# A change to a kernel

A Trainium2 kernel in Tile. Each change is traced through the code before it is run; then its result is given, and at the end why.

## The inputs

From the reference program:

~~~python
D_MODEL = 1024
BATCH = 1
SEQ = 1024
DEPTH = 1
N_HEADS_DIFF = 8
HEAD_DIM_DIFF = 64
V_DIM_DIFF = 2 * HEAD_DIM_DIFF
Q_BLOCK = 128
N_HEADS_GLA = 4
KEY_DIM_GLA = D_MODEL // 2 // N_HEADS_GLA
VAL_DIM_GLA = D_MODEL // N_HEADS_GLA
GLA_RANK = 16
GLA_TAU = 16.0
GLA_CHUNK = 64
N_GROUPS = 4
EXPERTS_PER_GROUP = 8
N_EXPERTS = N_GROUPS * EXPERTS_PER_GROUP
TOP_K_IN_GROUP = 2
D_EXPERT = D_MODEL // 2
MOE_BLOCK = 128
LN_EPS = 1e-5
DEEPNORM_ALPHA = (2.0 * DEPTH) ** 0.25
DEEPNORM_BETA = (8.0 * DEPTH) ** -0.25
W_QA = N_HEADS_DIFF * 2 * HEAD_DIM_DIFF
W_KA = N_HEADS_DIFF * 2 * HEAD_DIM_DIFF
W_VA = N_HEADS_DIFF * V_DIM_DIFF
W_QB = N_HEADS_GLA * KEY_DIM_GLA
W_KB = N_HEADS_GLA * KEY_DIM_GLA
W_VB = N_HEADS_GLA * VAL_DIM_GLA
W_GB = N_HEADS_GLA * VAL_DIM_GLA
W_AB = GLA_RANK
W_GATES = 2 * D_MODEL
IN_WIDTHS = (W_QA, W_KA, W_VA, W_QB, W_KB, W_VB, W_GB, W_AB, W_GATES)
D_IN = W_QA + W_KA + W_VA + W_QB + W_KB + W_VB + W_GB + W_AB + W_GATES
~~~

The reference program's inputs, by name, type and shape:

~~~text
x: float32 [1, 1024, 1024]
c: float32 [1, 1024]
w_ada: float32 [1, 1024, 6144]
b_ada: float32 [1, 6144]
w_in: float32 [1, 1024, 8208]
b_gates: float32 [1, 2048]
w_alpha: float32 [1, 16, 512]
b_alpha: float32 [1, 512]
lambda_q1: float32 [1, 64]
lambda_k1: float32 [1, 64]
lambda_q2: float32 [1, 64]
lambda_k2: float32 [1, 64]
diff_norm_g: float32 [1, 128]
gla_norm_g: float32 [1, 256]
w_branch_a: float32 [1, 1024, 1024]
w_branch_b: float32 [1, 1024, 1024]
w_out: float32 [1, 1024, 1024]
ln1_g: float32 [1, 1024]
ln1_b: float32 [1, 1024]
w_router_g: float32 [1, 1024, 4]
b_router_g: float32 [1, 4]
w_router_e: float32 [1, 1024, 32]
b_router_e: float32 [1, 32]
w_gate_e: float32 [1, 32, 1024, 512]
w_up_e: float32 [1, 32, 1024, 512]
w_down_e: float32 [1, 32, 512, 1024]
ln2_g: float32 [1, 1024]
ln2_b: float32 [1, 1024]
~~~

## The kernel

This version passes the check below. Parts that the changes do not touch are left out, as marked.

~~~python
from contextlib import ExitStack
import numpy as np
import concourse.bass as bass
import concourse.tile as tile
from concourse import mybir
from concourse.masks import make_identity
F32 = mybir.dt.float32
F32R = mybir.dt.float32r
BF = mybir.dt.bfloat16
I32 = mybir.dt.int32
U32 = mybir.dt.uint32
AF = mybir.ActivationFunctionType
ALU = mybir.AluOpType
AX = mybir.AxisListType
PSUM = bass.MemoryType.PSUM
# ... lines 16 to 18 left out
NF, N256, N192, N128, N64 = 1, 4, 6, 8, 19
NS = 32 - NF
# ... lines 21 to 27 left out
END = place_rows(NS)[0]
NU = -(-END // 128)
NOV = 24
NRAW = 8
def bcast(ap1, n=128):
    return bass.AP(tensor=ap1.tensor, offset=ap1.offset, ap=[[0, n]] + [list(x) for x in ap1.ap])
def rstd(nc, pool, src, mhalf, name):
    st = pool.tile([128, 2, 6], F32, tag="st_bn", name=f"st_{name}")
# ... lines 36 to 40 left out
    rs = pool.tile([128, 1], F32, tag="st_rs", name=f"rs_{name}")
    nc.gpsimd.tensor_tensor(rs, mv[:, 1:2], mhalf, op=ALU.pow)
    return mv[:, 0:1], rs
def standardize(nc, pool, src, dst, mhalf, name, act=False):
    mu, rs = rstd(nc, pool, src, mhalf, name)
# ... lines 46 to 51 left out
        nc.vector.tensor_scalar(dst, src, mu, rs, op0=ALU.subtract, op1=ALU.mult)
class Moe:
    def __init__(self, tc, ctx, early, cst, wr, br, rows):
        self.tc, self.nc, self.cst = tc, tc.nc, cst
        self.x1 = {}
        nc = tc.nc
        dram = ctx.enter_context(tc.tile_pool(name="moe_dram", bufs=1, space=DRAM))
        self.u2d = dram.tile([1024, 1024], F32, name="u2d")
        self.yd = dram.tile([(NU + NOV) * 128, 1024], F32, name="yd")
        keep = ctx.enter_context(tc.tile_pool(name="moe_keep", bufs=1, reuse_waits="tile"))
        self.keep = keep
        early = early.enter_context(tc.tile_pool(name="moe_early", bufs=1, reuse_waits="tile"))
        self.wts = keep.tile([128, 8, 2], F32, name="wts")
        self.posi = keep.tile([128, 8, 2], I32, name="posi")
        self.idx = keep.tile([128, NU + NOV], I32, name="idx")
        self.eidi = keep.tile([1, 32], I32, name="eidi")
        self.ovei = keep.tile([1, NOV], I32, name="ovei")
        self.novi = keep.tile([1, 1], I32, name="novi")
        self.o1 = keep.tile([128, 8, 32], F32, name="o1")
        self.o2 = keep.tile([128, 8, 32], F32, name="o2")
        self.rank = keep.tile([128, 8, 32], F32, name="rank")
        self.cnt = keep.tile([128, 32], F32, name="cnt")
        nc.gpsimd.memset(self.cnt, 0.0)
        self.idxf = keep.tile([128, NF], F32, name="idxf")
        nc.gpsimd.memset(self.idxf, 0.0)
        self.xw = keep.tile([128, 8, 5], F32, name="xw")
        self.wrs = early.tile([128, 8, 36], F32, name="wrs"); nc.scalar.dma_start(self.wrs, wr)
        self.brs = early.tile([128, 36], F32, name="brs"); nc.scalar.dma_start(self.brs, bcast(br))
        iota = lambda t, pat, base, cm: nc.gpsimd.iota(t, pattern=pat, base=base, channel_multiplier=cm,
                                                       allow_small_or_imprecise_dtypes=True)
        self.ii = keep.tile([128, 128], F32, name="ii"); iota(self.ii, [[1, 128]], 0, 0)
        self.tri = early.tile([128, 128], BF, name="tri")
        nc.gpsimd.memset(self.tri, 1.0)
        nc.gpsimd.affine_select(self.tri, self.tri, pattern=[[1, 128]], base=0, channel_multiplier=-1,
                                compare_op=ALU.is_gt, fill=0.0)
        self.onesb = early.tile([128, 128], BF, name="onesb"); nc.gpsimd.memset(self.onesb, 1.0)
        self.tokid = keep.tile([128, 8], F32, name="tokid"); iota(self.tokid, [[128, 8]], 0, 1)
        self.dg = keep.tile([128, 4], F32, name="dg"); iota(self.dg, [[-1, 4]], 4, 0)
        self.de = keep.tile([128, 32], F32, name="de"); iota(self.de, [[-1, 32]], 32, 0)
        self.th8 = keep.tile([128, 8], F32, name="th8"); iota(self.th8, [[128, 8]], 0, 0)
        self.on32 = keep.tile([128, 32], F32, name="on32"); nc.gpsimd.memset(self.on32, 1.0)
# ... lines 93 to 102 left out
    def route(self, i0, i1, lgt, pr, pps):
        nc = self.nc
        V = nc.vector
# ... lines 106 to 123 left out
        L = lgt[:, w]
        go = t(4, "go")
        gm = firstmax(L[:, :, 0:4], 4, self.dg, "g", go)
        V.tensor_scalar(go, go, 1.0, 1e30, op0=ALU.subtract, op1=ALU.mult)
# ... lines 128 to 135 left out
        V.tensor_tensor(A, o1, o2, op=ALU.add)
        pA = pps.tile([128, n + 1, 32], F32, tag="tr", name=f"pA{i0}")
# ... lines 138 to 148 left out
        V = nc.vector
        pf = pps.tile([128, NF], F32, tag="tr", name=f"pf{i0}")
# ... lines 151 to 159 left out
        V.tensor_tensor(self.idxf, pf, self.idxf, op=ALU.add)
# ... lines 161 to 164 left out
        V = nc.vector
# ... lines 166 to 170 left out
        V.scalar_tensor_tensor(gs, ed, 1.0, gs, op0=ALU.add, op1=ALU.mult)
        V.reciprocal(self.wts[:, :, 0], gs)
        V.tensor_tensor(self.wts[:, :, 1], self.wts[:, :, 0], ed, op=ALU.mult)
    def place(self, p1, pr, pps):
        nc = self.nc
        V = nc.vector
# ... lines 177 to 180 left out
            r = pr.tile([128, n], dt, tag="hL" if n <= 512 else "xL", name=name, bufs=2 if n <= 512 else 3)
# ... lines 182 to 184 left out
        V.scalar_tensor_tensor(key, cnt, 32.0, self.de, op0=ALU.mult, op1=ALU.add)
        ks = key[:, NF:32]
        big = t([128, NS, NS], "bigc")
        V.tensor_tensor(big, ks.unsqueeze(1).to_broadcast([128, NS, NS]), ks.unsqueeze(2).to_broadcast([128, NS, NS]), op=ALU.is_gt)
        er = t([128, NS], "er")
        V.tensor_reduce(er, big, axis=AX.X, op=ALU.add)
        eqc = t([128, NS, NS], "eqc")
        iN = ii[:, 0:NS]
        V.tensor_tensor(eqc, er.unsqueeze(1).to_broadcast([128, NS, NS]),
                        iN.unsqueeze(2).to_broadcast([128, NS, NS]), op=ALU.is_equal)
        V.tensor_tensor(eqc, eqc, iN.unsqueeze(1).to_broadcast([128, NS, NS]), op=ALU.mult)
        eid = t([128, NS], "eid")
        V.tensor_reduce(eid, eqc, axis=AX.X, op=ALU.add)
# ... lines 198 to 202 left out
        g, d = t([128, NS], "g"), t([128, NS], "d")
# ... lines 204 to 211 left out
        V.tensor_tensor(ex, cnt, cap, op=ALU.subtract)
# ... lines 213 to 216 left out
        V.tensor_reduce(nov, exm, axis=AX.X, op=ALU.add)
        ovc = t([128, 32], "ovc")
        V.tensor_tensor_scan(ovc, self.on32, nov, 0.0, op0=ALU.mult, op1=ALU.add)
        ob = t([128, 32], "ob")
        V.tensor_tensor(ob, ovc, nov, op=ALU.subtract)
        V.tensor_scalar(ob, ob, 128.0, float(NU * 128), op0=ALU.mult, op1=ALU.add)
        V.tensor_tensor(ob, ob, cap, op=ALU.subtract)
        V.tensor_tensor(ob, ob, base, op=ALU.subtract)
        P_ = t([128, 8, 32], "P_")
        b8 = lambda a: a.unsqueeze(1).to_broadcast([128, 8, 32])
        V.tensor_tensor(P_, self.rank, b8(cap), op=ALU.is_ge)
        V.tensor_tensor(P_, P_, b8(ob), op=ALU.mult)
        V.tensor_tensor(P_, P_, self.rank, op=ALU.add)
        V.tensor_tensor(P_, P_, b8(base), op=ALU.add)
        pos = t([128, 8, 2], "pos")
        pm = t([128, 8, 32], "pm")
        for j, o in enumerate((self.o1, self.o2)):
            V.tensor_tensor(pm, P_, o, op=ALU.mult)
            V.tensor_reduce(pos[:, :, j], pm, axis=AX.X, op=ALU.add)
        V.tensor_copy(self.posi, pos)
        blk, off = t([128, 8, 2], "blk", I32), t([128, 8, 2], "off", I32)
        V.tensor_scalar(blk, self.posi, 7, None, op0=ALU.logical_shift_right)
        V.tensor_scalar(off, self.posi, 127, None, op0=ALU.bitwise_and)
# ... lines 240 to 242 left out
        W = NU + NOV
# ... lines 244 to 248 left out
        ptb = pps.tile([128, W], F32, tag="tr", name="ptb")
# ... lines 250 to 253 left out
            for q in range(8):
                nc.tensor.matmul(ptb, oh[:, q, :], rb[:, 8 * h + q, :], start=h + q == 0, stop=h + q == 8)
        V.tensor_copy(self.idx[:, NF:], ptb[:, NF:])
        V.tensor_copy(self.novi, ovc[0:1, 31:32])
        ovx = t([128, NOV, 32], "ovx")
        V.tensor_tensor(ovx, ovc.unsqueeze(1).to_broadcast([128, NOV, 32]),
                        ii[:, 0:NOV].unsqueeze(2).to_broadcast([128, NOV, 32]), op=ALU.is_le)
        ove = t([128, NOV], "ove")
        V.tensor_reduce(ove, ovx, axis=AX.X, op=ALU.add)
        V.tensor_scalar(ove, ove, 31.0, None, op0=ALU.min)
        V.tensor_copy(self.ovei, ove[0:1, :])
    def experts(self, wg, wu, wd, g2d, out, ln2_g, ln2_b, x1d):
        tc, nc = self.tc, self.nc
# ... lines 267 to 273 stand in the diff
        n_raw = 0
        phl = wx.enter_context(tc.tile_pool(name="hl", bufs=3, reuse_waits="tile", side="right"))
        def load(e, which, nm, pool=None, halves=(0, 1), fixed={}):
            src, n = ((wg, 512), (wu, 512), (wd, 1024))[which]
            res = []
            for q in halves:
                nonlocal n_raw
                if q in fixed:
                    raw = fixed[q]
                else:
                    tag, n_raw = "raw" if pool else f"raw{n_raw % NRAW}", n_raw + 1
                    raw = (pool or praw).tile([128, 2048], F32, tag=tag, name=f"raw{nm}_{which}{q}")
                s = src[e:e + 1] if isinstance(e, int) else src[bass.DynSlice(e, 1)]
                nc.sync.dma_start(raw, s[:, q].rearrange("o p n -> p (o n)"))
                res.append((raw, n))
            return res
        def split(half, pool=None):
            raw, n = half
            H = (pool or phl).tile([128, 2048], F32R, tag="wH", name="wH")
            L = (pool or phl).tile([128, 2048], F32R, tag="wL", name="wL")
            for g in range(2):
                s = slice(g * 1024, (g + 1) * 1024)
                S.copy(H[:, s], raw[:, s])
                V.tensor_tensor(L[:, s], raw[:, s], H[:, s].bitcast(F32), op=ALU.subtract)
            return [(H[:, k * n:(k + 1) * n], L[:, k * n:(k + 1) * n]) for k in range(2048 // n)]
        sp = [phl.tile([128, 2048], F32, tag=t, name=f"rawf0s{j}") for j, t in enumerate(("wL", "wH"))]
# ... lines 300 to 306 stand in the diff
        ptr = wp.enter_context(tc.tile_pool(name="ptr", bufs=2, space=PSUM, reuse_waits="tile"))
        g2 = pc.tile([128, 1024], F32, name="g2")
        g2h = pc.tile([128, 512], F32, name="g2h")
        g2q = pc.tile([128, 256], F32, name="g2q")
        def g2_loads():
            nc.gpsimd.dma_start(g2, bcast(g2d))
            for c in range(2):
                nc.gpsimd.dma_start(g2h[c * 64:c * 64 + 64], bcast(g2d[c * 512:c * 512 + 512], 64))
            for c in range(4):
                nc.gpsimd.dma_start(g2q[c * 32:c * 32 + 32], bcast(g2d[c * 256:c * 256 + 256], 32))
        def gather(ixcol, nm):
            xg = px.tile([128, 1024], F32, tag="xg", name=f"xg{nm}")
            self.last_gather = nc.gpsimd.indirect_dma_start(out=xg, out_offset=None, in_=u2d,
                                         in_offset=bass.IndirectOffsetOnAxis(ap=ixcol, axis=0),
                                         bounds_check=1023, oob_is_err=False)
            return xg
        def x_T(xg, nm):
# ... lines 324 to 330 stand in the diff
                xg = gather(idx[:, u:u + 1] if isinstance(u, int) else u, f"u{u}" if isinstance(u, int) else "ov")
            H = px.tile([128, 8, 128], F32R, tag="xH", name="xH", bufs=3)
            L = px.tile([128, 8, 128], F32R, tag="xL", name="xL", bufs=3)
            for s, pt in x_T(xg, f"u{u}" if isinstance(u, int) else "ov"):
# ... lines 335 to 344 stand in the diff
        def x_pair(u):
            xg = gather(idx[:, u:u + 1], f"u{u}")
            T = [px.tile([128, 8, 128], F32R, tag=t, name="x2", bufs=3) for t in ("xH", "xL")]
            for s, pt in x_T(xg, f"u{u}"):
                for j in range(2):
                    p = pt[:, :, j * 64:j * 64 + 64]
                    S.copy(T[j][:, s, 0:64], p)
                    V.tensor_tensor(T[j][:, s, 64:128], p, T[j][:, s, 0:64].bitcast(F32), op=ALU.subtract)
# ... lines 353 to 427 stand in the diff
                p = pgu.tile([128, 512], F32, tag="gu", name="pf")
                for q, (r, n) in enumerate(raws[m_]):
# ... lines 430 to 546 stand in the diff
                units.append((p0, m))
                p0, n = p0 + m, n - m
            def xs():
                res = []
                for p, m in units:
                    u = p // 128
                    if m == 128:
                        res.append(x_hl(u))
                        continue
                    if u not in TX:
# ... lines 557 to 612 stand in the diff
        wo_ = ExitStack()
        prov = wo_.enter_context(tc.tile_pool(name="rawov", bufs=2, reuse_waits="tile"))
        n_ov = nc.values_load(self.novi[0:1, 0:1], min_val=0, max_val=NOV)
        with tc.For_i(0, n_ov, 1) as it:
# ... lines 617 to 624 stand in the diff
        pf = fin.enter_context(tc.tile_pool(name="fin", bufs=4, reuse_waits="tile"))
        ys = {}
        def y_rows(i):
            ys[i] = []
            for j in range(2):
                y = pf.tile([128, 1024], F32, tag=f"y{j}", name=f"y{j}_{i}", bufs=6)
                nc.gpsimd.indirect_dma_start(out=y, out_offset=None, in_=yd,
                                             in_offset=bass.IndirectOffsetOnAxis(ap=self.posi[:, i, j:j + 1], axis=0),
                                             bounds_check=(NU + NOV) * 128 - 1, oob_is_err=False)
                ys[i].append(y)
        pf2 = fin.enter_context(tc.tile_pool(name="finp", bufs=4, space=PSUM, reuse_waits="tile"))
        order = (4, 5, 6, 7, 0, 1, 2, 3)
        for n, i in enumerate(order):
            for m in order[n:n + 4] if n == 0 else order[n + 3:n + 4]:
                y_rows(m)
            y0, y1 = ys[i]
            ps = pf2.tile([128, 1024], F32, tag="ps", name=f"fs{i}")
            sm = pf.tile([128, 4], F32, tag="sm", name=f"sm{i}")
            terms = [(dg[0][:, i, :], y0), (dg[1][:, i, :], y1)]
            if i > 3:
                terms.insert(0, (ident, xts[i]))
            for k, (w, y) in enumerate(terms):
                for c in range(2):
                    s = slice(c * 512, c * 512 + 512)
                    MM(ps[:, s], w, y[:, s], start=k == 0, stop=y is y1)
            if i > 3:
                S.activation(y0, ps, AF.Identity, accum_out=sm[:, 0:1])
            else:
                V.scalar_tensor_tensor(y0, ps, 1.0, xts[i], op0=ALU.mult, op1=ALU.add, accum_out=sm[:, 0:1])
# ... lines 654 to 657 left out
            V.scalar_tensor_tensor(y0, y0, sm[:, 0:1], lg, op0=ALU.add, op1=ALU.mult)
            V.scalar_tensor_tensor(y1, y0, sm[:, 2:3], lb, op0=ALU.mult, op1=ALU.add)
            nc.sync.dma_start(out[i * 128:(i + 1) * 128, :], y1)
        fin.close()
        wx.close()
KP = 0
FMAX = 3.4028234663852886e38
def mixer(tc, A, cst, x1d, rowsd, moe, keep):
    nc = tc.nc
    V, S, PE, G = nc.vector, nc.scalar, nc.tensor, nc.gpsimd
    MM = PE.matmul
    ident, mhalf = cst["ident"], cst["mhalf"]
    mctx = ExitStack()
    dram = mctx.enter_context(tc.tile_pool(name="mx_dram", bufs=1, space=DRAM))
# ... lines 672 to 679 left out
    ps_pj = mctx.enter_context(tc.tile_pool(name="ps_pj", bufs=2, space=PSUM, reuse_waits="tile"))
    ps_sc = mctx.enter_context(tc.tile_pool(name="ps_sc", bufs=2, space=PSUM, reuse_waits="tile"))
    ps_tr = mctx.enter_context(tc.tile_pool(name="ps_tr", bufs=1, space=PSUM, reuse_waits="tile"))
    ps_pv = mctx.enter_context(tc.tile_pool(name="ps_pv", bufs=1, space=PSUM, reuse_waits="tile"))
    pc = mctx.enter_context(tc.tile_pool(name="mxc", bufs=1, reuse_waits="tile"))
# ... lines 685 to 691 left out
    V.tensor_scalar(cond, cond, 1.0, None, op0=ALU.add)
    V.reciprocal(cond, cond)
    V.tensor_tensor(cond, cond, cc, op=ALU.mult)
    pw = mctx.enter_context(tc.tile_pool(name="pw", bufs=3, reuse_waits="tile"))
    uctx = ExitStack()
    up = uctx.enter_context(tc.tile_pool(name="uT", bufs=1, reuse_waits="tile", side="right"))
    uH = [up.tile([128, 1024], F32R, name=f"uH{k}") for k in range(8)]
    uL = [up.tile([128, 1024], F32R, name=f"uL{k}") for k in range(8)]
    def split(raw, H, L):
        S.copy(H, raw)
        V.tensor_tensor(L, raw, H.bitcast(F32), op=ALU.subtract)
    wlast = [None]
    def wchunk(src, nm):
        raw = pw.tile([128, 8, 128], F32, tag="wr", name=f"wr_{nm}", bufs=3)
        wlast[0] = nc.sync.dma_start(raw, src)
        H = pw.tile([128, 8, 128], F32R, tag="wH", name=f"wH_{nm}", bufs=2)
        L = pw.tile([128, 8, 128], F32R, tag="wL", name=f"wL_{nm}", bufs=2)
        split(raw, H, L)
        return H, L
    def projT(ps, w, half):
        H, L = w
# ... lines 713 to 717 left out
    st = ExitStack()
    pa = st.enter_context(tc.tile_pool(name="start", bufs=2, reuse_waits="tile"))
    p1 = st.enter_context(tc.tile_pool(name="start1", bufs=1, reuse_waits="tile"))
    xs, was = [], []
# ... lines 722 to 740 left out
        raw = pw.tile([128, 512], F32, tag="wr", name=f"wvr{c}_{k}", bufs=3)
# ... lines 742 to 748 left out
    def v_evac(ps, c, i):
# ... lines 750 to 755 left out
        H = pa.tile([128, 512], F32R, tag="veH", name=f"veH{c}_{i}")
        L = pa.tile([128, 512], F32R, tag="veL", name=f"veL{c}_{i}")
        split(ps, H, L)
        for T, D in ((H, vdH), (L, vdL)):
# ... lines 760 to 785 left out
    def u_cols(k):
# ... lines 787 to 798 left out
        for h in range(2):
            pt = ps_tr.tile([128, 512], F32, tag="tr", name=f"ptx{k}_{h}")
# ... lines 801 to 828 left out
    ls = pc.tile([128, 2], F32, name="ls")
    V.tensor_reduce(ls, lpr, axis=AX.X, op=ALU.add)
# ... lines 831 to 833 left out
    V.tensor_scalar(lam, lam, 0.2, None, op0=ALU.add)
    lab = pc.tile([128, 1], F32, name="lab")
    V.tensor_scalar(lab, lam, -1.0, None, op0=ALU.mult)
    V.tensor_tensor(lab, lab, lam, op=ALU.max)
    V.tensor_scalar(lab, lab, 1.0, None, op0=ALU.max)
    V.tensor_scalar(lab.bitcast(U32), lab.bitcast(U32), 0x7F800000, None, op0=ALU.bitwise_and)
# ... lines 840 to 846 left out
    V.tensor_scalar(sthr, sig, FMAX, sig, op0=ALU.mult, op1=ALU.mult)
    seps = pc.tile([128, 1], F32, name="seps")
    V.tensor_scalar(seps, sig, EPS, sig, op0=ALU.mult, op1=ALU.mult)
    V.tensor_scalar(dgc, dgc, 0.8, None, op0=ALU.mult)
# ... lines 851 to 854 left out
        ps = ps_pj.tile([128, 512], F32, tag="pj", name=f"v0_{i}")
# ... lines 856 to 873 left out
    pq = gl.enter_context(tc.tile_pool(name="qk", bufs=2, reuse_waits="tile"))
    at = ExitStack()
    pb = at.enter_context(tc.tile_pool(name="att", bufs=2, reuse_waits="tile"))
    p1 = at.enter_context(tc.tile_pool(name="att1", bufs=1, reuse_waits="tile"))
    def gates(n):
        w = wchunk(A["wgt"][n], f"g{n}")
        for half in range(2):
# ... lines 881 to 888 left out
        for half in range(2):
# ... lines 890 to 900 left out
        for half in range(2):
# ... lines 902 to 915 left out
        for half in range(2):
# ... lines 917 to 920 left out
        for half in range(2):
# ... lines 922 to 925 left out
    def head(h, B, SQ, SK, kL):
# ... lines 927 to 931 left out
        for P in range(4):
# ... lines 933 to 957 left out
            nk = 2 * P + 2
            for g in range(P + 1):
                pt = ps_tr.tile([128, 512], F32, tag="tr", name=f"pta{h}_{P}{g}")
                last = g == P
                w = 384 if last else 512
                for kk in range(2):
                    kb = 2 * g + kk
                    for qi in range(2):
                        if last and kk == 1 and qi == 0:
                            continue
                        c0 = 256 if (last and kk == 1) else kk * 256 + qi * 128
# ... lines 969 to 982 left out
        for half in range(2):
# ... lines 984 to 1009 left out
    nh = 8
    cur = qk(0)
    heads0 = {}
    for h in range(nh):
        V.tensor_scalar(B0, B0, 0.5, None, op0=ALU.mult)
        head(h, B0, *cur)
        if h + 1 < nh:
            cur = qk(h + 1)
# ... lines 1018 to 1026 left out
    pg = gl.enter_context(tc.tile_pool(name="gla", bufs=2, reuse_waits="tile"))
    p1 = gl.enter_context(tc.tile_pool(name="gla1", bufs=1, reuse_waits="tile"))
# ... lines 1029 to 1033 left out
    ab = p1.tile([32, 1024], F32, name="ab")
    for half in range(2):
        s = slice(half * 512, half * 512 + 512)
        ps = ps_pj.tile([32, 512], F32, tag="pj", name=f"ab{half}")
# ... lines 1038 to 1046 left out
    V.tensor_scalar(si, si, 31, None, op0=ALU.bitwise_and)
# ... lines 1048 to 1051 left out
    V.tensor_scalar(df, df, 0.0, None, op0=ALU.is_ge)
    for hs in lev:
        a_ = p1.tile([128, 32], F32, tag="ma", name=f"ma{hs}")
        b_ = p1.tile([128, 32], F32, tag="mb", name=f"mb{hs}")
        V.tensor_scalar(a_, xf, float(hs), None, op0=ALU.is_ge)
        V.tensor_scalar(b_, xf, float(2 * hs if hs else 1), None, op0=ALU.is_lt)
        V.tensor_tensor(a_, a_, b_, op=ALU.mult)
        V.tensor_tensor(a_, a_, df, op=ALU.mult)
# ... lines 1060 to 1064 left out
        for half in range(2):
            s = slice(half * 512, half * 512 + 512)
            la = pg.tile([128, 512], F32, tag="la", name=f"la{h}_{half}", bufs=1)
            lb_ = pg.tile([128, 512], F32, tag="lb", name=f"lb{h}_{half}", bufs=1)
# ... lines 1069 to 1079 left out
    def gcore(h, qT, kT, cum, vb):
        def fresh(tag, bufs=1):
            return pg.tile([128, 1024], F32, tag=tag, name=f"{tag}{h}", bufs=bufs)
# ... lines 1083 to 1087 left out
        for li, hs in enumerate((64, 32) + lev):
# ... lines 1089 to 1105 left out
                p = ps_tr.tile([64, 8, 64], F32, tag="tr", name=f"p64_{h}")
# ... lines 1107 to 1110 left out
                p = ps_tr.tile([128, 8, 32], F32, tag="tr", name=f"p32_{h}")
# ... lines 1112 to 1130 left out
        S.activation(kh, kh, AF.Exp, scale=1.0 / 16)
        V.tensor_tensor(kh, kh, kT, op=ALU.mult)
        S.activation(qh, cum, AF.Exp, scale=1.0 / 16)
        V.tensor_tensor(qh, qh, qT, op=ALU.mult)
# ... lines 1135 to 1137 left out
        for g in range(2):
            pt = ps_tr.tile([128, 4, 128], F32, tag="tr", name=f"ptk{h}_{g}")
# ... lines 1140 to 1144 left out
        st = None
        for c in range(8):
# ... lines 1147 to 1155 left out
            if c < 7:
                pu = ps_tr.tile([128, 256], F32, tag="tr", name=f"pu{h}_{c}")
                MM(pu, khn[:, c, :], vb[:, c, :], start=True, stop=True)
                sn = pg.tile([128, 256], F32, tag="st", name=f"st{h}_{c}")
# ... lines 1160 to 1163 left out
                st = sn
        for half in range(2):
# ... lines 1166 to 1184 left out
        for half in range(2):
# ... lines 1186 to 1190 left out
    nxt = glin(0, *gq0)
    for h in range(4):
        cur = nxt
        gcore(h, *cur)
        if h < 3:
            nxt = glin(h + 1, *gproj(h + 1))
# ... lines 1197 to 1202 left out
    pz = keep.enter_context(tc.tile_pool(name="x1", bufs=4, reuse_waits="tile", side="right"))
    p1 = br.enter_context(tc.tile_pool(name="br1", bufs=1, reuse_waits="tile", side="right"))
    pt_ = br.enter_context(tc.tile_pool(name="brt", bufs=2, reuse_waits="tile"))
    pd = br.enter_context(tc.tile_pool(name="br", bufs=1, reuse_waits="tile"))
    po = br.enter_context(tc.tile_pool(name="outp", bufs=2, reuse_waits="tile"))
# ... lines 1208 to 1235 left out
        H, L = wchunk(A[src][n], f"{src}{n}_{half}")
        ps = ps_pj.tile([128, 512], F32, tag="pj", name=f"{src}{n}_{half}")
# ... lines 1238 to 1244 left out
        V.tensor_tensor(g, ps, g, op=ALU.mult)
        return g
    def branches(half, a_, ga, b_, between={}):
# ... lines 1248 to 1255 left out
    rows = {}
# ... lines 1257 to 1259 left out
    def row_loads():
        for n, src in (("g1", rowsd[3]), ("l1g", A["ln1_g"]), ("l1b", A["ln1_b"]), ("sc2", rowsd[1]), ("sh2", rowsd[0])):
            rows[n] = po.tile([128, 1024], F32, name=n, bufs=1)
# ... lines 1263 to 1281 left out
        S.activation(junk, src, AF.Square, bias=nmu, accum_out=sm[:, 0:1])
        V.scalar_tensor_tensor(tmp, src, nmu, g, op0=ALU.add, op1=ALU.mult)
# ... lines 1284 to 1293 left out
        pc4 = ps_tr.tile([128, 4, 36], F32, tag="tr", name="prc")
# ... lines 1295 to 1302 left out
    def out_tile(i):
# ... lines 1304 to 1306 left out
        for h in range(2):
            pool, tag = (ps_pj, "pj") if i > 3 else ((ps_tr, "tr"), (ps_pv, "pv"))[h]
            pt = pool.tile([128, 4, 128], F32, tag=tag, name=f"put{i}_{h}")
# ... lines 1310 to 1317 left out
        lg = lgt[:, i, :]
# ... lines 1319 to 1369 left out
                H = pd.tile([128, 512], F32R, tag=f"{'ab'[c]}H{k + q}", name=f"woH{c}_{k + q}", bufs=1)
                L = pd.tile([128, 512], F32R, tag=f"{'ab'[c]}L{k + q}", name=f"woL{c}_{k + q}", bufs=1)
                split(raw[:, q, :], H, L)
                wo[k + q, c] = H, L
    ps = {}
# ... lines 1375 to 1418 left out
def whole(tc, A, out):
    nc = tc.nc
    with ExitStack() as ctx:
# ... lines 1422 to 1424 left out
        ident = p.tile([128, 128], F32, name="ident")
# ... lines 1426 to 1451 left out
~~~

## The check

Each version is built for the chip and then run in the instruction-level simulator with its race detector on. The run must end, and the outputs must be finite and agree with the reference within bounds. A version can fail by a data race, a semaphore race, a deadlock, NaN or inf, wrong values, a read of memory that it has not written, or a refusal by the build. The simulator fills memory that was never written with NaN and refuses most reads of bytes that still belong to an earlier tile. Tile gives a tile its slot at its first write; tiles of one tag take their slots in the order in which the code first writes them, while other ready work may be reordered; a deadlock over slots is found when the kernel is built.

## Change 1, to the kernel above

~~~diff
--- before.py
+++ after.py
@@ -267,7 +267,10 @@
         V, S = nc.vector, nc.scalar
         ident, mhalf = self.cst["ident"], self.cst["mhalf"]
         idx, yd, u2d = self.idx, self.yd, self.u2d
-        MM = nc.tensor.matmul
+        def MM(*a, **kw):
+            return tc.keep_in_program_order(nc.tensor.matmul(*a, **kw))
+        def transpose(*a):
+            return tc.keep_in_program_order(nc.tensor.transpose(*a))
         wx, wp = ExitStack(), ExitStack()
         wr_ = ExitStack()
         praw = wr_.enter_context(tc.tile_pool(name="raw", bufs=1, reuse_waits="tile"))
@@ -300,7 +303,7 @@
         f0 = [load(0, 0, "f0"), load(0, 1, "f0")]
         f0.append(load(0, 2, "f0", fixed={0: sp[1], 1: sp[0]}))
         px = wx.enter_context(tc.tile_pool(name="px", bufs=2, reuse_waits="tile", side="right"))
-        pxs = wx.enter_context(tc.tile_pool(name="pxs", bufs=2, reuse_waits="tile", side="right"))
+        pxs = wx.enter_context(tc.tile_pool(name="pxs", bufs=1, reuse_waits="tile", side="right"))
         pc = wx.enter_context(tc.tile_pool(name="pxc", bufs=1, reuse_waits="tile", side="right"))
         pgu = wp.enter_context(tc.tile_pool(name="pgu", bufs=4, space=PSUM, reuse_waits="tile"))
         py = wp.enter_context(tc.tile_pool(name="py", bufs=2, space=PSUM, reuse_waits="tile"))
@@ -324,7 +327,7 @@
             for h in range(2):
                 pt = ptr.tile([128, 4, 128], F32, tag="tr", name=f"tr{nm}_{h}")
                 for k in range(4):
-                    nc.tensor.transpose(pt[:, k, :], xg[:, (h * 4 + k) * 128:(h * 4 + k + 1) * 128], ident)
+                    transpose(pt[:, k, :], xg[:, (h * 4 + k) * 128:(h * 4 + k + 1) * 128], ident)
                 yield slice(h * 4, h * 4 + 4), pt
         def x_hl(u, xg=None):
             if xg is None:
@@ -335,10 +338,10 @@
                 S.copy(H[:, s, :], pt)
                 V.tensor_tensor(L[:, s, :], pt, H[:, s, :].bitcast(F32), op=ALU.subtract)
             return H, L
-        def x_small(u, xg=None):
+        def x_small(u, tag, xg=None):
             if xg is None:
                 xg = gather(idx[:, u:u + 1], f"u{u}")
-            T = pxs.tile([128, 8, 128], F32, tag="xT", name=f"xT{u}")
+            T = pxs.tile([128, 8, 128], F32, tag=tag, name=f"xT{u}")
             for s, pt in x_T(xg, f"u{u}"):
                 V.tensor_copy(T[:, s, :], pt)
             return T
@@ -353,75 +356,79 @@
             return T
         def mm3(ps, x, w, k0, nk, s=slice(0, 512)):
             for k, (wh, wl) in enumerate(w, k0):
-                terms = ((x[0], wh), (x[1], wh), (x[0], wl)) if len(x) == 2 else ((x[0], wh), (x[0], wl))
+                terms = ((x[0], wl), (x[0], wh), (x[1], wh)) if len(x) == 2 else ((x[0], wl), (x[0], wh))
                 for j, (a, b) in enumerate(terms):
-                    MM(ps, a[:, k, :], b[:, s], start=k + j == 0, stop=k == nk - 1 and b is wl)
+                    MM(ps, a[:, k, :], b[:, s], start=k + j == 0, stop=k == nk - 1 and j == len(terms) - 1)
         def halves(ps, nm, tag, bufs):
             t = px.tile([64, 512], F32, tag=tag, name=nm, bufs=bufs)
             S.copy(t, ps[64:128])
             V.tensor_tensor(t, ps[0:64], t, op=ALU.add)
             return t
-        def big(half, xs, ydst, st=nc.gpsimd, pool=None):
-            X = xs()
-            n = len(X)
-            w = split(half(0, 0), pool)
-            yield
-            ps = [[None] * n, [None] * n]
-            hs = []
-            order = ((0, 0), (0, 1), (1, 0), (1, 1), (2, 0))
-            for j, (m, q) in enumerate(order[:4]):
-                after = split(half(*order[j + 1]), pool)
-                for u in range(n):
+        class Big:
+            order = ((0, 0), (0, 1), (1, 0), (1, 1), (2, 0), (2, 1))
+            def __init__(self, half, xs, ydst, st=nc.gpsimd, pool=None):
+                self.half, self.xs, self.ydst, self.st, self.pool = half, xs, ydst, st, pool
+                self.w, self.ps, self.hs, self.hT = {}, {}, [], []
+            def rows(self):
+                self.X = self.xs()
+            def split(self, *ks):
+                for k in ks:
+                    self.w[k] = split(self.half(*self.order[k]), self.pool)
+            def up(self, k, mid=lambda: None):
+                m, q = self.order[k]
+                for u, X in enumerate(self.X):
                     if q == 0:
-                        ps[m][u] = pgu.tile([128, 512], F32, tag="gu", name=("pg", "pu")[m])
-                    mm3(ps[m][u], X[u], w, q * 4, 8)
-                w = after
-                if (m, q) == (0, 1):
-                    for u in range(n):
-                        if len(X[u]) == 1:
-                            sg = halves(ps[0][u], "sgh", "sg", 4)
+                        self.ps[m, u] = pgu.tile([128, 512], F32, tag="gu", name=("pg", "pu")[m])
+                    mm3(self.ps[m, u], X, self.w[k][:2], q * 4, 8)
+                    if u == 0:
+                        mid()
+                    mm3(self.ps[m, u], X, self.w[k][2:], q * 4 + 2, 8)
+                if q == 0:
+                    return
+                for u, X in enumerate(self.X):
+                    ps = self.ps[m, u]
+                    if m == 0:
+                        if len(X) == 1:
+                            sg = halves(ps, "sgh", "sg", 2)
                             S.activation(sg, sg, AF.Silu)
                         else:
-                            sg = px.tile([128, 512], F32, tag="sg", name="sg", bufs=4)
-                            S.activation(sg, ps[0][u], AF.Silu)
-                        hs.append(sg)
-                if j < 3:
-                    yield
-            w += split(half(2, 1), pool)
-            hT = []
-            for u in range(n):
-                if len(X[u]) == 1:
-                    t = halves(ps[1][u], "uph", "ys", 2)
-                    V.tensor_tensor(hs[u], t, hs[u], op=ALU.mult)
-                    T = px.tile([128, 4, 128], F32R, tag="hH", name="h2")
-                    H, L = T[:, :, 0:64], T[:, :, 64:128]
-                    hT.append((T,))
-                    m = 64
-                else:
-                    V.tensor_tensor(hs[u], ps[1][u], hs[u], op=ALU.mult)
-                    H = px.tile([128, 4, 128], F32R, tag="hH", name="hH")
-                    L = px.tile([128, 4, 128], F32R, tag="hL", name="hL")
-                    hT.append((H, L))
-                    m = 128
-                pt = ptr.tile([128, 4, m], F32, tag="tr", name="trh")
-                for k in range(4):
-                    nc.tensor.transpose(pt[:, k, :], hs[u][:, k * 128:(k + 1) * 128], ident[0:m, 0:m])
-                S.copy(H, pt)
-                V.tensor_tensor(L, pt, H.bitcast(F32), op=ALU.subtract)
-            yield
-            for u in range(n):
-                ys = px.tile([128, 1024], F32, tag="ys", name="ys")
-                for c in range(2):
-                    s = slice(c * 512, c * 512 + 512)
-                    yp = py.tile([128, 512], F32, tag="y", name="yp")
-                    mm3(yp, hT[u], w, 0, 4, s)
-                    if len(X[u]) == 1:
-                        t = halves(yp, "yh", "sg", 4)
-                        V.tensor_tensor(ys[0:64, s], t, g2[0:64, s], op=ALU.mult)
+                            sg = px.tile([128, 512], F32, tag="sg", name="sg")
+                            S.activation(sg, ps, AF.Silu)
+                        self.hs.append(sg)
                     else:
-                        V.tensor_tensor(ys[:, s], yp, g2[:, s], op=ALU.mult)
-                st.dma_start(ydst[u], ys if len(X[u]) == 2 else ys[0:64])
-            yield
+                        t = halves(ps, "uph", "ys", 2) if len(X) == 1 else ps
+                        V.tensor_tensor(self.hs[u], t, self.hs[u], op=ALU.mult)
+            def turn(self):
+                for u, X in enumerate(self.X):
+                    if len(X) == 1:
+                        T = px.tile([128, 4, 128], F32R, tag="hH", name="h2")
+                        H, L = T[:, :, 0:64], T[:, :, 64:128]
+                        self.hT.append((T,))
+                        m = 64
+                    else:
+                        H = px.tile([128, 4, 128], F32R, tag="hH", name="hH")
+                        L = px.tile([128, 4, 128], F32R, tag="hL", name="hL")
+                        self.hT.append((H, L))
+                        m = 128
+                    pt = ptr.tile([128, 4, m], F32, tag="tr", name="trh")
+                    for k in range(4):
+                        transpose(pt[:, k, :], self.hs[u][:, k * 128:(k + 1) * 128], ident[0:m, 0:m])
+                    S.copy(H, pt)
+                    V.tensor_tensor(L, pt, H.bitcast(F32), op=ALU.subtract)
+            def down(self):
+                w = self.w[4] + self.w[5]
+                for u, X in enumerate(self.X):
+                    ys = px.tile([128, 1024], F32, tag="ys", name="ys")
+                    for c in range(2):
+                        s = slice(c * 512, c * 512 + 512)
+                        yp = py.tile([128, 512], F32, tag="y", name="yp")
+                        mm3(yp, self.hT[u], w, 0, 4, s)
+                        if len(X) == 1:
+                            t = halves(yp, "yh", "sg", 2)
+                            V.tensor_tensor(ys[0:64, s], t, g2[0:64, s], op=ALU.mult)
+                        else:
+                            V.tensor_tensor(ys[:, s], yp, g2[:, s], op=ALU.mult)
+                    self.st.dma_start(self.ydst[u], ys if len(X) == 2 else ys[0:64])
         def full32(raws, T, ydst):
             ps = []
             for m_ in range(2):
@@ -430,117 +437,86 @@
                     for k in range(4):
                         MM(p, T[:, q * 4 + k, :], r[:, k * 512:k * 512 + 512], start=q + k == 0, stop=q + k == 4)
                 ps.append(p)
-            h = px.tile([128, 512], F32, tag="sg", name="hf", bufs=4)
+            h = px.tile([128, 512], F32, tag="sg", name="hf")
             S.activation(h, ps[0], AF.Silu)
             V.tensor_tensor(h, ps[1], h, op=ALU.mult)
             pt = ptr.tile([128, 4, 128], F32, tag="tr", name="trf")
             for k in range(4):
-                nc.tensor.transpose(pt[:, k, :], h[:, k * 128:(k + 1) * 128], ident)
+                transpose(pt[:, k, :], h[:, k * 128:(k + 1) * 128], ident)
             hT = px.tile([128, 4, 128], F32, tag="hH", name="hTf")
             S.copy(hT, pt)
             d = raws[2]
             ys = px.tile([128, 1024], F32, tag="ys", name="ysf")
             for c in range(2):
-                yp = py.tile([128, 512], F32, tag="y", name="ypf")
+                yp = pgu.tile([128, 512], F32, tag="gu", name="ypf")
                 for k in range(4):
                     o = (k % 2) * 1024 + c * 512
                     MM(yp, hT[:, k, :], d[k // 2][0][:, o:o + 512], start=k == 0, stop=k == 3)
                 V.tensor_tensor(ys[:, c * 512:c * 512 + 512], yp, g2[:, c * 512:c * 512 + 512], op=ALU.mult)
             nc.gpsimd.dma_start(ydst, ys)
-        def small64(r, half, xs, c0, p0):
-            T = xs()
-            yield
-            ps = pgu.tile([128, 512], F32, tag="gu", name=f"ps{r}")
-            for k in range(8):
-                if k % 4 == 0:
-                    a, b = half(0, k // 4)[0], half(1, k // 4)[0]
-                x = T[:, k, c0:c0 + 64]
-                s = slice((k % 4) * 512, (k % 4) * 512 + 512)
-                MM(ps[0:64, :], x, a[:, s], start=k == 0, stop=k == 7)
-                MM(ps[64:128, :], x, b[:, s], start=k == 0, stop=k == 7)
-                if k == 3:
-                    yield
-            sg = px.tile([128, 512], F32, tag="sg", name=f"sg{r}", bufs=4)
-            S.activation(sg[64:128, :], ps[0:64, :], AF.Silu)
-            h = px.tile([64, 512], F32, tag="sg", name=f"h{r}", bufs=4)
-            V.tensor_tensor(h, ps[64:128, :], sg[64:128, :], op=ALU.mult)
-            pt = ptr.tile([128, 4, 64], F32, tag="tr", name=f"trh{r}")
-            for k in range(4):
-                nc.tensor.transpose(pt[:, k, :], h[:, k * 128:(k + 1) * 128], ident[0:64, 0:64])
-            hT = px.tile([128, 4, 64], F32, tag="hH", name=f"hT{r}")
-            V.tensor_copy(hT, pt)
-            yield
-            d = [half(2, 0), half(2, 1)]
-            yp = pgu.tile([128, 512], F32, tag="gu", name=f"yp{r}")
-            for k in range(4):
-                for c in range(2):
-                    o = (k % 2) * 1024 + c * 512
-                    MM(yp[c * 64:c * 64 + 64, :], hT[:, k, :], d[k // 2][0][:, o:o + 512], start=k == 0, stop=k == 3)
-            ys = px.tile([128, 512], F32, tag="ys", name=f"ys{r}")
-            V.tensor_tensor(ys, yp, g2h, op=ALU.mult)
-            for c in range(2):
-                nc.gpsimd.dma_start(yd[p0:p0 + 64, c * 512:c * 512 + 512], ys[c * 64:c * 64 + 64, :])
-            yield
-        def small32(r, half, xs, c0, p0, st=nc.gpsimd):
-            T = xs()
-            yield
-            ps = pgu.tile([128, 256], F32, tag="gu", name=f"ps{r}")
-            for k in range(8):
-                if k % 4 == 0:
-                    ab = half(0, k // 4)[0], half(1, k // 4)[0]
-                x = T[:, k, c0:c0 + 32]
-                for g in range(4):
-                    o = (k % 4) * 512 + (g % 2) * 256
-                    MM(ps[g * 32:g * 32 + 32, :], x, ab[g // 2][:, o:o + 256], start=k == 0, stop=k == 7)
-                if k == 3:
-                    yield
-            sg = px.tile([128, 256], F32, tag="sg", name=f"sg{r}", bufs=4)
-            S.activation(sg[64:128, :], ps[0:64, :], AF.Silu)
-            h = px.tile([64, 256], F32, tag="sg", name=f"h{r}", bufs=4)
-            V.tensor_tensor(h, ps[64:128, :], sg[64:128, :], op=ALU.mult)
-            pt = ptr.tile([128, 2, 64], F32, tag="tr", name=f"trh{r}")
-            for k in range(2):
-                nc.tensor.transpose(pt[:, k, :], h[:, k * 128:(k + 1) * 128], ident[0:64, 0:64])
-            hT = px.tile([128, 2, 64], F32, tag="hH", name=f"hT{r}")
-            V.tensor_copy(hT, pt)
-            yield
-            d = [half(2, 0), half(2, 1)]
-            yp = pgu.tile([128, 256], F32, tag="gu", name=f"yp{r}")
-            for k in range(4):
-                hk = hT[:, k % 2, (k // 2) * 32:(k // 2) * 32 + 32]
-                for c in range(4):
-                    o = (k % 2) * 1024 + c * 256
-                    MM(yp[c * 32:c * 32 + 32, :], hk, d[k // 2][0][:, o:o + 256], start=k == 0, stop=k == 3)
-            ys = px.tile([128, 256], F32, tag="ys", name=f"ys{r}")
-            V.tensor_tensor(ys, yp, g2q, op=ALU.mult)
-            for c in range(4):
-                st.dma_start(yd[p0:p0 + 32, c * 256:c * 256 + 256], ys[c * 32:c * 32 + 32, :])
-            yield
-        def whole_of(gen):
-            for _ in gen:
-                pass
+        class Small:
+            def __init__(self, r, n, half, xs, c0, p0, st=nc.gpsimd):
+                self.r, self.n, self.half, self.xs, self.c0, self.p0, self.st = r, n, half, xs, c0, p0, st
+            def rows(self):
+                self.T = self.xs()
+            def load(self):
+                self.w = {k: self.half(*k)[0] for k in ((0, 0), (1, 0), (0, 1), (1, 1), (2, 0), (2, 1))}
+            def up(self, q):
+                n, c = self.n, 128 // self.n
+                w = 1024 // c
+                if q == 0:
+                    self.ps = py.tile([128, w], F32, tag="y", name=f"ps{self.r}")
+                ps = self.ps
+                for k in range(q * 4, q * 4 + 4):
+                    x = self.T[:, k, self.c0:self.c0 + n]
+                    for g in range(c):
+                        m, o = divmod(g * w, 512)
+                        o += (k % 4) * 512
+                        MM(ps[g * n:g * n + n, :], x, self.w[m, q][:, o:o + w], start=k == 0, stop=k == 7)
+                if q == 0:
+                    return
+                sg = px.tile([128, w], F32, tag="ls", name=f"sg{self.r}")
+                S.activation(sg[64:128, :], ps[0:64, :], AF.Silu)
+                self.h = px.tile([64, w], F32, tag="ls", name=f"h{self.r}")
+                V.tensor_tensor(self.h, ps[64:128, :], sg[64:128, :], op=ALU.mult)
+            def turn(self):
+                nk = 8 * self.n // 128
+                pt = ptr.tile([128, nk, 64], F32, tag="tr", name=f"trh{self.r}")
+                for k in range(nk):
+                    transpose(pt[:, k, :], self.h[:, k * 128:(k + 1) * 128], ident[0:64, 0:64])
+                self.hT = px.tile([128, nk, 64], F32, tag="lT", name=f"hT{self.r}", bufs=1)
+                V.tensor_copy(self.hT, pt)
+            def down(self):
+                n, c = self.n, 128 // self.n
+                w = 1024 // c
+                yp = py.tile([128, w], F32, tag="y", name=f"yp{self.r}")
+                for k in range(4):
+                    hk = self.hT[:, k, :] if n == 64 else self.hT[:, k % 2, (k // 2) * 32:(k // 2) * 32 + 32]
+                    for g in range(c):
+                        o = (k % 2) * 1024 + g * w
+                        MM(yp[g * n:g * n + n, :], hk, self.w[2, k // 2][:, o:o + w], start=k == 0, stop=k == 3)
+                ys = px.tile([128, w], F32, tag="ys", name=f"ys{self.r}")
+                V.tensor_tensor(ys, yp, g2h if n == 64 else g2q, op=ALU.mult)
+                for g in range(c):
+                    self.st.dma_start(yd[self.p0:self.p0 + n, g * w:g * w + w], ys[g * n:g * n + n, :])
         xg0 = gather(idx[:, 0:1], "u0")
-        T0 = x_small(0, xg0)
+        T0 = x_small(0, "xT64", xg0)
         with tc.issue_after(self.last_gather.ins):
             g2_loads()
         full32(f0, T0, yd[0:128, :])
         self.place(pc, px, ptr)
         TS, TX = {}, {}
-        def placed(r, after=None, **kw):
+        def placed(r, **kw):
             e = nc.sync.value_load(self.eidi[0:1, NF + r:NF + r + 1], min_val=0, max_val=31)
             half = lambda m, q: load(e, m, f"r{r}", halves=(q,))[0]
-            if after:
-                got = {(m, q): half(m, q) for m, q in ((0, 0), (1, 0), (0, 1), (1, 1), (2, 0), (2, 1))}
-                half = lambda m, q: got[m, q]
-                after()
             p0, n = place_rows(r)
             if n <= 64:
                 u, c0 = divmod(p0, 128)
                 def rows():
                     if (u, n) not in TS:
-                        TS[u, n] = x_small(u)
+                        TS[u, n] = x_small(u, f"xT{n}")
                     return TS[u, n]
-                return (small64 if n == 64 else small32)(r, half, rows, c0, p0, **kw)
+                return Small(r, n, half, rows, c0, p0, **kw)
             units = []
             while n:
                 m = 64 if n == 64 or p0 % 128 else 128
@@ -557,56 +533,104 @@
                         TX[u] = x_pair(u)
                     res.append((TX[u][p % 128 // 64],))
                 return res
-            return big(half, xs, [yd[p:p + m, :] for p, m in units])
-        def chain(rs, steps):
-            cur = None
-            for n, r in enumerate(rs):
-                if cur is None:
-                    cur = placed(r)
-                    next(cur)
-                for j in range(steps):
-                    if j == steps - 1 and n + 1 < len(rs):
-                        ahead = placed(rs[n + 1])
-                        next(ahead)
-                    next(cur)
-                    yield
-                if n + 1 < len(rs):
-                    cur = ahead
-        heavy = list(range(N128))
-        light = []
-        for n in range(max(N64 - N128, NS - 3 - N64)):
-            light += [r for r in (N128 + n,) if r < N64] + [r for r in (N64 + n,) if r < NS - 3]
-        nh, nl = 5 * len(heavy), 3 * len(light)
-        hc, lc = chain(heavy, 5), chain(light, 3)
-        done = 0
-        for j in range(nh):
-            next(hc)
-            while done < nl and done * nh < (j + 1) * nl:
-                next(lc)
-                done += 1
-        for g in (hc, lc):
-            for _ in g:
-                pass
-        xts = dict(self.x1)
-        l2 = []
-        def last_loads():
+            return Big(half, xs, [yd[p:p + m, :] for p, m in units])
+        large = [r for r in (0, 1, N192, N256, N256 + 1, 2, 3, N192 + 1)]
+        assert sorted(large) == list(range(N128))
+        small = []
+        for n in range(max(N64 - N128, NS - N64)):
+            small += [r for r in (N64 + n,) if r < NS] + [r for r in (N128 + n,) if r < N64]
+        queue = list(small)
+        ahead = None
+        def small_ahead():
+            nonlocal ahead
+            if queue:
+                r = queue.pop(0)
+                ahead = placed(r, **({} if queue else dict(st=nc.scalar)))
+                ahead.rows()
+            else:
+                ahead = None
+        last, turned = None, False
+        def turn():
+            nonlocal turned
+            if last and not turned:
+                last.turn()
+                turned = True
+        def small_block():
+            nonlocal last, turned
+            cur = ahead
+            late = last and not turned
+            if late:
+                turn()
+            elif last:
+                last.down()
+            cur.load()
+            if not queue:
+                behind_loads()
+            cur.up(0)
+            if late:
+                last.down()
+            cur.up(1)
+            last, turned = cur, False
+            small_ahead()
+        xl2 = []
+        def behind_loads():
             rows = phl.tile([128, 2, 1024], F32, tag="wH", name="l2")
             for j, src in enumerate((ln2_g, ln2_b)):
                 nc.sync.dma_start(rows[:, j], bcast(src))
-                l2.append(rows[:, j])
+            xl2.append(rows)
             for i in range(0, 4, 2):
                 t = phl.tile([128, 2, 1024], F32, tag="wL", name=f"x1f{i}")
                 nc.sync.dma_start(t, x1d[i * 128:(i + 2) * 128, :].rearrange("(c p) d -> p c d", p=128))
-                xts[i], xts[i + 1] = t[:, 0], t[:, 1]
-        for r in (NS - 3, NS - 2):
-            whole_of(placed(r))
-        whole_of(placed(NS - 1, last_loads, st=nc.scalar))
-        lg, lb = l2
+                xl2.append(t)
+        cur = placed(large[0])
+        cur.rows()
+        small_ahead()
+        cur.split(0)
+        cur.up(0)
+        cur.split(1)
+        for n, r in enumerate(large):
+            slots = 4 if r < N256 else 2 if r < N192 else 1
+            if slots > 1 and n:
+                small_block()
+            cur.split(2)
+            cur.up(1, turn)
+            if slots > 2:
+                small_block()
+            cur.split(3)
+            cur.up(2, turn)
+            if slots > 3:
+                small_block()
+            cur.split(4)
+            cur.up(3, turn)
+            nxt = placed(large[n + 1]) if n + 1 < len(large) else None
+            if nxt:
+                nxt.rows()
+            cur.split(5)
+            if nxt:
+                nxt.split(0)
+            small_block()
+            cur.turn()
+            if nxt:
+                nxt.up(0, turn)
+            elif ahead:
+                small_block()
+            cur.down()
+            if nxt:
+                nxt.split(1)
+            cur = nxt
+        while ahead:
+            small_block()
+        turn()
+        last.down()
+        xts = dict(self.x1)
+        for i in range(4):
+            xts[i] = xl2[1 + i // 2][:, i % 2]
+        lg, lb = xl2[0][:, 0], xl2[0][:, 1]
         wr_.close()
         self.weights(pc)
         dg = []
         for j in range(2):
-            t = pxs.tile([128, 8, 128], F32, tag="xT", name=f"dg{j}")
+            t = pxs.tile([128, 8, 128], F32, tag=("xT64", "xT32")[j], name=f"dg{j}")
             for i in range(8):
                 V.tensor_scalar(t[:, i, :], ident, self.wts[:, i, j:j + 1], None, op0=ALU.mult)
             dg.append(t)
@@ -617,8 +641,15 @@
             e = nc.sync.value_load(self.ovei[0:1, bass.DynSlice(it, 1)], min_val=0, max_val=31)
             ixc = px.tile([128, 1], I32, tag="ixc", name="ixc")
             nc.sync.dma_start(ixc, idx[:, bass.DynSlice(it + NU, 1)])
-            whole_of(big(lambda m, q: load(e, m, "ov", prov, halves=(q,))[0], lambda: [x_hl(ixc)],
-                [yd.rearrange("(u p) d -> u p d", p=128)[bass.DynSlice(it + NU, 1)].rearrange("o p d -> p (o d)")], st=nc.sync, pool=prov))
+            b = Big(lambda m, q: load(e, m, "ov", prov, halves=(q,))[0], lambda: [x_hl(ixc)],
+                    [yd.rearrange("(u p) d -> u p d", p=128)[bass.DynSlice(it + NU, 1)].rearrange("o p d -> p (o d)")], nc.sync, prov)
+            b.rows()
+            for k in range(4):
+                b.split(k)
+                b.up(k)
+            b.turn()
+            b.split(4, 5)
+            b.down()
         wo_.close()
         wp.close()
         fin = ExitStack()
~~~

### Trace

1. Hunks in order.
- `MM` and a new `transpose` go through `tc.keep_in_program_order`: TensorE order only.
- `pxs` drops to `bufs=1`. `x_small` takes a tag, `xT64` or `xT32`.
- `mm3` puts the `wl` term first and moves `stop`.
- The generator `big` becomes class `Big`: tags `wH`/`wL`, `gu`, `sg` (4 to 2 buffers), `hH`/`hL`, `ys`, `y`.
- `full32` takes its `yp` from `pgu`.
- `small64` and `small32` become `Small`: PSUM moves from `gu` to `y`; new SBUF tags `ls` (2) and `lT` (1).
- The chains become a hand schedule: `large`, `queue`, `small_block`, `behind_loads`.
- `dg` tiles use the two `xT` tags; the overflow loop drives `Big` directly.

2. Is `mm3` still one accumulation group? `start=k + j == 0` is true only at k=0, j=0. `up` calls it with `self.w[k][:2]` from q*4, then `[2:]` from q*4+2. For q=1 the last k is 7 and `stop` falls on j = len-1. For `down`, `self.w[4] + self.w[5]` gives 2+2 pairs, k 0..3, nk=4. The order of the terms changes only rounding. `mid()` runs transposes inside an open group, but into a `ptr` tile; PSUM tiles are padded to a bank, and the Trainium skill's PSUM page confines a `first_mm` clear to the output's own bank. Closed.

3. How many `small_block` calls occur, and when does `behind_loads` fire? It keeps one `wH` and two `wL` slots of 3 until the end, so firing before the large experts finish would starve `split`. `small` has 12 ranks 19..30 and 11 ranks 8..18, which is 23. Per large expert: r=0 (n=0) 3; r=1 4; r=6 1; r=4 2; r=5 2; r=2 4; r=3 4; r=7 1. That is 21. The `elif ahead` call makes 22, and `while ahead` makes 23. At the start of call k the queue holds 23-k entries, so `if not queue` is true only in call 23, after the last `cur.down()`. `ahead` is never None when a block starts. Closed by that count.

4. Do `wH`/`wL` (3 slots) cycle? split(0), up(0), split(1), split(2): w1 and w2 live. split(3) follows up(1): w2, w3. split(4) follows up(2): w3, w4. split(5) follows up(3): w4, w5. `nxt.split(0)` makes three. `nxt.up(0, turn)` and `cur.down()` precede `nxt.split(1)`, so every wait is met by an earlier TensorE instruction. The `sp` tiles in these tags end with `full32`. Closed.

5. Do the eight one-slot `raw` tags deadlock? A `Small` takes s..s+5, with down weights in s+4 and s+5 held until its `down`. Normal case: one split at s+6, then `last.down()` before `cur.load()`. Worst case is r=6: after the final block of r=1 come r6.split(1..5) and r4.split(0), six loads in s+6..s+11, that is s+6, s+7, s..s+3. Those last four are freed by the small's own up(0) and up(1), already issued. s+4 is first wanted by the next `cur.load()`, after `last.down()`. Six is exactly what fits. For r=4 and r=5 there are five after the inner block; for r=7 five, with no `nxt`.

6. What of the late path, where `cur.load()` and `cur.up(0)` precede `last.down()`? It occurs in calls 22 and 23, where no large `up` lies between blocks. With no split between, cur takes s+6, s+7, s..s+3, while last still needs s+4 and s+5. No overlap. First trip: f0 uses raw0..3 (which=2 is `fixed`); splits 0, 1, 2 use raw4, 5, 6; the first small uses raw7, raw0..4; all are free by then, raw4 through split(0). Closed.

7. Can PSUM `y` (2 banks) block? In the late path, `cur.up(0)` holds one for `ps`, `last.down()` uses the other for `yp`, then `cur.up(1)` finishes `ps`. A large `down` runs only between complete blocks. `gu` has 4: a large expert with two units uses 2+2; `ps[0,*]` is read in up(1), `ps[1,*]` in up(3), both before `nxt.up(0)`. `ptr` has 2. Total 8 banks. Closed.

8. Small SBUF tags. `ls`: sg1, h1, sg2, h2 over two slots; h1 is read by the last small's `turn`, which precedes the next `up(1)` either through `up(…, turn)` or `if late`. `lT`, one slot: each `down` precedes the next `turn`. `sg`, two slots: at most two units hold `hs` until `cur.turn()`; the next large writes `sg` in its up(1), after `cur.down()`. `halves(yp, "yh", "sg", 2)` runs after the turn. `hH`/`hL` are released by `down` before the next large turn. `uph` and `ys` share two slots and each is read at once or stored. No cycle.

9. Does a single `xT64` or `xT32` buffer destroy cached rows? `TS[u, n]` keeps a tile for neighbouring ranks. 64-row ranks and 32-row ranks each run in increasing order, and `small_ahead()` comes after `cur.up(1)`, the last reader of `T`. A new unit's first write therefore waits only on earlier reads. A unit shared by both sizes has separate keys and tags. `T0` is read in `full32` only. The `dg` tiles come after the last small. Closed.

10. Do `xH`/`xL` (3) survive the order 0,1,6,4,5,2,3,7? `nxt.rows()` follows `cur.up(3)`, the last read of cur's rows. The pair cached in `TX` for ranks 4 and 5 uses one `xH` and one `xL`; rank 5 follows rank 4 directly, needing one more of each. `place_rows` is left out, so exact unit numbers are not visible, but the old order also put 4 and 5 side by side. Three slots cover this.

11. `Small` indices. n=64: c=2, w=512, `divmod(g * w, 512)` gives m=0 and 1 with o=0, the old gate and up. n=32: w=256, g=0..3 gives (0,0),(0,256),(1,0),(1,256), the old `ab[g // 2]` and `(g % 2) * 256`. Output partitions g*n start at 0/32/64/96 or 0/64, whole quadrants, so each `start` clears only its own, as the PSUM page of the Trainium skill measures it. `down` uses o=(k%2)*1024+g*w, matching `small64` and `small32`. Names resolve: inside `Big.split`, `split` is the enclosing function, since a class body is not a method's scope; `last`, `turned` and `ahead` are bound before use.

12. The tail. `turn()` and `last.down()` finish rank 30; its stores use `nc.scalar`, a DMA-capable queue. `xl2[0]` holds the gain and bias, and `xl2[1 + i // 2][:, i % 2]` the x1 rows 0..3, written by `behind_loads` and read in the final loop before `wx.close()`. Overflow: `prov` has two `wH`; `split(4, 5)` after up(3) needs both, and w2, w3 are done. `b.rows()` returns a two-part X, so `down` stores 128 rows on sync.

13. Space: `sg` gives back 4 KiB, `ls` takes 4 KiB, `lT` adds 1 KiB, `pxs` stays at 8 KiB. The total cannot be formed with lines left out. `tc.keep_in_program_order` is not defined in the printed lines, nor is its behaviour across `For_i` shown; no verdict rests on it.

14. Weighing. No printed line yields a cycle, an early read or a wrong index. The riskiest new access is the `raw` rotation around r=6, where six loads go by while the small's down weights wait; it closes because s+4 is first reused by `cur.load()`, after `elif last: last.down()`. What remains is the 1 KiB of growth and the unseen ordering helper. The forecast is that the version passes.

Verdict before the run: it passes the check (chance of passing: 77 in 100).

### Result

The version passed the check. It also gave the right result on a Trainium2 chip.

## Why change 1 passed

A near version deadlocked:

~~~text
DeadlockException: Deadlock detected!
Tile rawr11_00_13975 (needed by I-13976, InstDMACopy from kernel.py::290) is waiting for a slot of tag 'raw1' of pool 'raw' (bufs=1); all of that tag's slots are held by rawr22_20_13675.
Tile xgu5_14705 (needed by I-14708, InstDMACopy from kernel.py::322) is waiting for a slot of tag 'xg' of pool 'px' (bufs=2); all of that tag's slots are held by xgu11_14310, xgu16_14187.
If the tiles on a line above must be live at the same time, raise bufs= for their tag or give some of them another tag.
  line 1468, in kernel: with tile.TileContext(nc) as tc:
~~~

From that version to this one (the hunks that bear on the fault; 6 others are left out):

~~~diff
--- before.py
+++ after.py
@@ -375,10 +375,13 @@
                 for k in ks:
                     self.w[k] = split(self.half(*self.order[k]), self.pool)
-            def up(self, k):
+            def up(self, k, mid=lambda: None):
                 m, q = self.order[k]
                 for u, X in enumerate(self.X):
                     if q == 0:
                         self.ps[m, u] = pgu.tile([128, 512], F32, tag="gu", name=("pg", "pu")[m])
-                    mm3(self.ps[m, u], X, self.w[k], q * 4, 8)
+                    mm3(self.ps[m, u], X, self.w[k][:2], q * 4, 8)
+                    if u == 0:
+                        mid()
+                    mm3(self.ps[m, u], X, self.w[k][2:], q * 4 + 2, 8)
                 if q == 0:
                     return
@@ -547,18 +550,26 @@
             else:
                 ahead = None
-        last = None
+        last, turned = None, False
+        def turn():
+            nonlocal turned
+            if last and not turned:
+                last.turn()
+                turned = True
         def small_block():
-            nonlocal last
+            nonlocal last, turned
             cur = ahead
-            if last:
-                last.turn()
+            late = last and not turned
+            if late:
+                turn()
+            elif last:
+                last.down()
             cur.load()
             if not queue:
                 behind_loads()
             cur.up(0)
-            if last:
+            if late:
                 last.down()
             cur.up(1)
-            last = cur
+            last, turned = cur, False
             small_ahead()
         xl2 = []
@@ -583,13 +594,13 @@
                 small_block()
             cur.split(2)
-            cur.up(1)
+            cur.up(1, turn)
             if slots > 2:
                 small_block()
             cur.split(3)
-            cur.up(2)
+            cur.up(2, turn)
             if slots > 3:
                 small_block()
             cur.split(4)
-            cur.up(3)
+            cur.up(3, turn)
             nxt = placed(large[n + 1]) if n + 1 < len(large) else None
             if nxt:
@@ -601,6 +612,6 @@
             cur.turn()
             if nxt:
-                nxt.up(0)
-            else:
+                nxt.up(0, turn)
+            elif ahead:
                 small_block()
             cur.down()
~~~

The easiest place to break is the one-slot `raw` rotation, where six large splits fall between two small blocks. Call 7 (r22) loads numbers 53 to 58, counting from 0 with f0 taking four; its `(2, 0)` load is 57, tag raw1. The next six, 59 to 64, are the splits 1 to 5 of rank 6 and split 0 of rank 4. Call 8 (r11) starts at 65, raw1 again.

In the near version `small_block` ran `cur.load()` and `cur.up(0)` before `last.down()`. The r11 `(0, 0)` load thus waited for r22's down weights, while r22's `down` stood behind an `up(0)` that needed that load. The message names this pair: `rawr11_00_13975` waits for 'raw1', held by `rawr22_20_13675`. The xg line is likely a consequence.

Here rank 6's first pass, `nxt.up(0, turn)`, has turned r22 right after call 7, so `elif last: last.down()` precedes `cur.load()`. The late order survives only in calls 22 and 23, with no split before them: those loads reach s+11, and slot s+4 returns at s+12. The rule comes from the code and the message: one slot per tag, first writes in code order, and `MM` kept in program order.

The trace in hindsight. Step 5 decided it: its worst case, the six loads around r=6, is exactly the r22 to r11 gap where the near version stopped. Step 6 closes the remaining late order, and step 3's 23 calls recount correctly. Step 10 rested on `place_rows`, which is left out, and step 13 on an undefined `tc.keep_in_program_order` and a space total that could not be formed. The pass settles the build, the space and the slot rotation, and the chip gave the right result.

To carry over. When work is software-pipelined over one-slot round-robin tags, count the loads between a tile's write and its last reader at the widest gap, and check that this reader is issued before the instruction that needs the slot's next load.
